# Relative-bias table matmuls and their evacuation moved behind the first Q/K projection group

A Trainium2 kernel in raw Bass, reviewed for correctness before it was run.

## The reference

~~~python
import jax, jax.numpy as jnp
from jax import lax
import numpy as np
D_MODEL = 1024
BATCH = 1
SEQ = 256
DEPTH = 1
HEAD_DIM = 64
ATT_GROUPS = ((128, 1), (512, 4), (2048, 16))
N_DIL = len(ATT_GROUPS)
HEADS_PER_GROUP = 4
N_ATT_HEADS = N_DIL * HEADS_PER_GROUP
ATT_W = N_ATT_HEADS * HEAD_DIM
ATT_OUT_W = HEADS_PER_GROUP * HEAD_DIM
BLK = 128
REL_BUCKETS = 32
REL_MAX_DIST = 2048
CHUNK = 128
GMLP_W = 768
GMLP_GROUPS = 12
GMLP_GD = GMLP_W // GMLP_GROUPS
N_BRANCH = 2
IN_W = 3 * ATT_W + 2 * GMLP_W + N_BRANCH * D_MODEL
N_EXPERTS = 32
TOP_K = 4
D_EXPERT = D_MODEL
SWIGLU_LIMIT = 7.0
SWIGLU_ALPHA = 1.702
MOE_BLK = 128
PLE_DIM = 256
EPS = 1e-6
kernel_name = "hybrid_dilated_gmlp_moe_block"
def _rmsnorm(x, g):
    xf = x.astype(jnp.float32)
    y = xf * lax.rsqrt(jnp.mean(xf * xf, axis=-1, keepdims=True) + EPS) * g.astype(jnp.float32)
    return y.astype(x.dtype)
def _t5_bucket(n):
    exact = REL_BUCKETS // 2
    nf = np.maximum(n, 1).astype(np.float32)
    large = exact + (np.log(nf / exact) / np.log(REL_MAX_DIST / exact) * (REL_BUCKETS - exact)).astype(np.int32)
    large = np.minimum(large, REL_BUCKETS - 1)
    return np.where(n < exact, n, large).astype(np.int32)
def _dilated_group(q, k, v, rel_bias_g, window, dilation):
    B, S, H, E = q.shape
    span = window // dilation
    unit = dilation * BLK
    Sp = -(-S // unit) * unit
    nb = Sp // unit
    def to_blocks(t):
        t = jnp.pad(t, ((0, 0), (0, Sp - S), (0, 0), (0, 0)))
        return t.reshape(B, nb, BLK, dilation, H, E)
    qb, kb, vb = to_blocks(q), to_blocks(k), to_blocks(v)
    def with_prev(t):
        prev = jnp.pad(t, ((0, 0), (1, 0), (0, 0), (0, 0), (0, 0), (0, 0)))[:, :-1]
        return jnp.concatenate([prev, t], axis=2)
    kk, vv = with_prev(kb), with_prev(vb)
    i = np.arange(BLK)[:, None]
    j = np.arange(2 * BLK)[None, :]
    dist = i + BLK - j
    band = (dist >= 0) & (dist <= span)
    bucket = _t5_bucket(np.clip(dist, 0, None) * dilation)
    bias = jnp.transpose(rel_bias_g[bucket], (2, 0, 1)).astype(jnp.float32)
    key_ok = (np.arange(nb)[:, None] * BLK + np.arange(2 * BLK)[None, :] - BLK) >= 0
    mask = jnp.asarray(band[None, :, :] & key_ok[:, None, :])
    logits = jnp.einsum('bnqrhe,bnkrhe->bnrhqk', qb, kk).astype(jnp.float32) * (E ** -0.5)
    logits = logits + bias[None, None, None]
    logits = jnp.where(mask[None, :, None, None], logits, -jnp.inf)
    m = jnp.max(logits, axis=-1, keepdims=True)
    w = jnp.exp(logits - m)
    den = jnp.sum(w, axis=-1)
    num = jnp.einsum('bnrhqk,bnkrhe->bnqrhe', w.astype(vv.dtype), vv).astype(jnp.float32)
    den_t = jnp.transpose(den, (0, 1, 4, 2, 3))
    lse = jnp.transpose(m[..., 0] + jnp.log(den), (0, 1, 4, 2, 3))
    out = (num / den_t[..., None]).reshape(B, Sp, H, E)[:, :S]
    lse = lse.reshape(B, Sp, H)[:, :S]
    return out, lse
def _dilated_attention(q, k, v, rel_bias):
    outs, lses = [], []
    for g, (window, dilation) in enumerate(ATT_GROUPS):
        o, l = _dilated_group(q[:, :, g], k[:, :, g], v[:, :, g],
                              rel_bias[:, g * HEADS_PER_GROUP:(g + 1) * HEADS_PER_GROUP], window, dilation)
        outs.append(o)
        lses.append(l)
    outs = jnp.stack(outs, axis=2)
    alpha = jax.nn.softmax(jnp.stack(lses, axis=2), axis=2)
    return jnp.sum(alpha[..., None] * outs, axis=2)
def _spatial_gating(u_raw, v_raw, ln_g, ln_b, w_s, b_s):
    B, S, _ = u_raw.shape
    zu = jax.nn.gelu(u_raw, approximate=False)
    zv = jax.nn.gelu(v_raw, approximate=False).astype(jnp.float32)
    mu = jnp.mean(zv, axis=-1, keepdims=True)
    var = jnp.mean(jnp.square(zv - mu), axis=-1, keepdims=True)
    vn = (zv - mu) * lax.rsqrt(var + EPS) * ln_g.astype(jnp.float32) + ln_b.astype(jnp.float32)
    vc = vn.reshape(B, S // CHUNK, CHUNK, GMLP_GROUPS, GMLP_GD)
    causal = jnp.asarray(np.tril(np.ones((CHUNK, CHUNK), np.float32)))
    w_c = w_s.astype(jnp.float32) * causal[None]
    mixed = jnp.einsum('gij,bcjgd->bcigd', w_c, vc) + b_s.astype(jnp.float32).T[None, None, :, :, None]
    return zu * mixed.reshape(B, S, GMLP_W).astype(zu.dtype)
def _moe(hn, w_router, b_router, w_gate_up, b_gate_up, w_down, b_down):
    B, S, D = hn.shape
    T = B * S
    xt = hn.reshape(T, D)
    logits = (xt @ w_router + b_router).astype(jnp.float32)
    top_val, top_idx = lax.top_k(logits, TOP_K)
    gate = jax.nn.softmax(top_val, axis=-1)
    A = T * TOP_K
    flat_e = top_idx.reshape(A).astype(jnp.int32)
    flat_tok = jnp.repeat(jnp.arange(T, dtype=jnp.int32), TOP_K)
    flat_gate = gate.reshape(A)
    order = jnp.argsort(flat_e)
    e_sorted = flat_e[order]
    counts = jnp.bincount(flat_e, length=N_EXPERTS).astype(jnp.int32)
    start = jnp.cumsum(counts) - counts
    blk_counts = (counts + MOE_BLK - 1) // MOE_BLK
    blk_end = jnp.cumsum(blk_counts)
    pad_start = (blk_end - blk_counts) * MOE_BLK
    rank = jnp.arange(A, dtype=jnp.int32) - start[e_sorted]
    dest = pad_start[e_sorted] + rank
    n_blocks = -(-A // MOE_BLK) + N_EXPERTS
    P = n_blocks * MOE_BLK
    slot_tok = jnp.full((P,), T, jnp.int32).at[dest].set(flat_tok[order])
    slot_gate = jnp.zeros((P,), jnp.float32).at[dest].set(flat_gate[order])
    block_expert = jnp.minimum(
        jnp.searchsorted(blk_end, jnp.arange(n_blocks, dtype=jnp.int32), side='right'), N_EXPERTS - 1)
    x_pad = jnp.concatenate([xt, jnp.zeros((1, D), xt.dtype)], axis=0)
    xb = x_pad[slot_tok].reshape(n_blocks, MOE_BLK, D)
    def expert_block(args):
        xe, e = args
        gu = xe @ w_gate_up[e] + b_gate_up[e]
        glu = jnp.minimum(gu[:, :D_EXPERT], SWIGLU_LIMIT)
        lin = jnp.clip(gu[:, D_EXPERT:], -SWIGLU_LIMIT, SWIGLU_LIMIT)
        act = glu * jax.nn.sigmoid(SWIGLU_ALPHA * glu) * (lin + 1.0)
        return act @ w_down[e] + b_down[e]
    yb = lax.map(expert_block, (xb, block_expert))
    y = yb.reshape(P, D) * slot_gate[:, None].astype(yb.dtype)
    out = jnp.zeros((T + 1, D), yb.dtype).at[slot_tok].add(y)[:T]
    return out.reshape(B, S, D)
def setup_inputs(seed: int = 0) -> dict:
    key = jax.random.key(seed)
    ks = jax.random.split(key, 24)
    f32 = jnp.float32
    nrm = lambda k, shape, s: jax.random.normal(k, shape, f32) * s
    L, D, E = DEPTH, D_MODEL, N_EXPERTS
    return {
        "x": nrm(ks[0], (BATCH, SEQ, D), 1.0),
        "p": nrm(ks[1], (DEPTH, BATCH, SEQ, PLE_DIM), 1.0),
        "g_mix": 1.0 + nrm(ks[2], (L, D), 0.05),
        "w_in": nrm(ks[3], (L, D, IN_W), D ** -0.5),
        "rel_bias": nrm(ks[4], (REL_BUCKETS, N_ATT_HEADS), 0.5),
        "w_att_out": nrm(ks[5], (L, ATT_OUT_W, D), ATT_OUT_W ** -0.5),
        "ln_v_g": 1.0 + nrm(ks[6], (L, GMLP_W), 0.05),
        "ln_v_b": nrm(ks[7], (L, GMLP_W), 0.02),
        "w_spatial": nrm(ks[8], (L, GMLP_GROUPS, CHUNK, CHUNK), CHUNK ** -0.5),
        "b_spatial": 1.0 + nrm(ks[9], (L, GMLP_GROUPS, CHUNK), 0.1),
        "w_gmlp_out": nrm(ks[10], (L, GMLP_W, D), GMLP_W ** -0.5),
        "w_out": nrm(ks[11], (L, D, D), D ** -0.5),
        "g_moe": 1.0 + nrm(ks[12], (L, D), 0.05),
        "w_router": nrm(ks[13], (L, D, E), D ** -0.5),
        "b_router": nrm(ks[14], (L, E), 0.01),
        "w_gate_up": nrm(ks[15], (L, E, D, 2 * D_EXPERT), D ** -0.5),
        "b_gate_up": nrm(ks[16], (L, E, 2 * D_EXPERT), 0.02),
        "w_down": nrm(ks[17], (L, E, D_EXPERT, D), D_EXPERT ** -0.5),
        "b_down": nrm(ks[18], (L, E, D), 0.02),
        "g_ple": 1.0 + nrm(ks[19], (L, D), 0.05),
        "w_ple_gate": nrm(ks[20], (L, D, D), D ** -0.5),
        "w_ple_proj": nrm(ks[21], (L, PLE_DIM, D), PLE_DIM ** -0.5),
        "g_final": 1.0 + nrm(ks[22], (D,), 0.05),
    }
def reference(x, p, g_mix, w_in, rel_bias, w_att_out, ln_v_g, ln_v_b, w_spatial, b_spatial,
              w_gmlp_out, w_out, g_moe, w_router, b_router, w_gate_up, b_gate_up, w_down, b_down,
              g_ple, w_ple_gate, w_ple_proj, g_final):
    B, S, D = x.shape
    splits = [int(c) for c in np.cumsum([ATT_W, ATT_W, ATT_W, GMLP_W, GMLP_W])]
    h = x
    for i in range(DEPTH):
        n1 = _rmsnorm(h, g_mix[i])
        z = n1 @ w_in[i]
        q, k, v, u_raw, v_raw, gate_logits = jnp.split(z, splits, axis=-1)
        hs = (B, S, N_DIL, HEADS_PER_GROUP, HEAD_DIM)
        att = _dilated_attention(q.reshape(hs), k.reshape(hs), v.reshape(hs), rel_bias)
        y_att = att.reshape(B, S, ATT_OUT_W).astype(h.dtype) @ w_att_out[i]
        y_gm = _spatial_gating(u_raw, v_raw, ln_v_g[i], ln_v_b[i], w_spatial[i], b_spatial[i]) @ w_gmlp_out[i]
        gates = jax.nn.sigmoid(gate_logits.reshape(B, S, N_BRANCH, D))
        merged = gates[:, :, 0] * y_att + gates[:, :, 1] * y_gm
        h = h + merged @ w_out[i]
        h = h + _moe(_rmsnorm(h, g_moe[i]), w_router[i], b_router[i], w_gate_up[i], b_gate_up[i],
                     w_down[i], b_down[i])
        ple_gate = jax.nn.sigmoid(_rmsnorm(h, g_ple[i]) @ w_ple_gate[i])
        h = h + ple_gate * (p[i] @ w_ple_proj[i])
    return _rmsnorm(h, g_final)
_drawn_inputs = setup_inputs
def setup_inputs(seed=0):
    import zlib
    import numpy as np
    out = dict(_drawn_inputs(seed))
    spreads = {}
    factors = {'ln_v_b': 3.908, 'b_gate_up': 5.944, 'b_down': 6.866, 'g_ple': 7.119}
    for name, (base, spread) in spreads.items():
        noise = np.random.default_rng([zlib.crc32(name.encode()), seed]).standard_normal(out[name].shape)
        drawn = base * np.exp(spread * noise) if base else spread * noise
        out[name] = __import__('jax').numpy.asarray(drawn.astype(out[name].dtype))
    for name, factor in factors.items():
        out[name] = (out[name] * factor).astype(out[name].dtype)
    return out
~~~

## The kernel before

This version passed the check below.

Parts that the change does not touch are left out, as marked.

~~~python
from contextlib import ExitStack
import concourse.bass as bass
import concourse.mybir as mybir
F32 = mybir.dt.float32
BF16 = mybir.dt.bfloat16
I32 = mybir.dt.int32
U32 = mybir.dt.uint32
ALU = mybir.AluOpType
ACT = mybir.ActivationFunctionType
AX = mybir.AxisListType
P = 128
D = 1024
KC = D // P
TB = 2
T = TB * P
HD = 64
SLOTS_PER_GROUP = 4
GROUPS = 3
HEADS = GROUPS * SLOTS_PER_GROUP
QKV = HEADS * HD
GM = 768
GMG = 12
UV0 = 3 * QKV
GATE0 = UV0 + 2 * GM
BLKN = 512
NB = D // BLKN
E = 32
TOP = 4
CAP = 64
PAIRS = E // 2
PASSES = T // CAP
BUCKETS = 32
SKEW = 384
EPS = 1e-6
BF16_ONE = 0x3F80
LIMIT = 7.0
ALPHA = 1.702
SLOT = 4096
RING = 8
EARLY = 6
ORDER = [0, 1, 2, 5, 6, 7, 3, 4]
LOADS = 12
UPL = 4
IDENT, TRIL, BEFORE, IOTA, CONSTS = 0, 128, 256, 384, 448
def in_widths():
    return [BLKN] * 4 + [QKV - BLKN] + [BLKN] * 7
def build(nc, ctx, a, out):
    def sb(name, shape, dt=F32):
        return ctx.enter_context(nc.sbuf_tensor(name, shape, dt))
    def sem(name):
        return ctx.enter_context(nc.semaphore(name))
# ... lines 52 to 74 left out
    ps = ctx.enter_context(nc.psum_tensor("ps", [P, 8, BLKN], F32))
# ... lines 76 to 86 left out
    gT = scratch[:, 0:1536].rearrange("p (c t) -> p c t", c=6)
    prob = stage[:, 0:1536].rearrange("p (b g s) -> p b g s", b=2, g=GROUPS)
    probT = stage[:, 1536:2304]
    sig = stage[:, 1024:2048].rearrange("p (b n) -> p b n", b=2)
    gated = stage[:, 2048:2560]
    ws_raw = stage[:, 0:1536].rearrange("p (g j) -> p g j", g=GMG)
    vals = stage[0:SLOTS_PER_GROUP, 1536:1536 + GROUPS * SKEW].rearrange("p (g u) -> p g u", g=GROUPS)
    xt_route = stage[:, 0:2048].rearrange("p (b c t) -> p b c t", b=TB, c=KC)
    raw_bgu = work[0:3 * E, 0:2 * D]
    uv = work[:, :].rearrange("p (b n) -> p b n", b=TB)
    onehot = late[0:BUCKETS + 1, 0:GROUPS * SKEW].rearrange("p (g u) -> p g u", g=GROUPS)
    wsT = late[:, :].rearrange("p (g i) -> p g i", g=GMG)
    lng, lnb = xn[:, 0, 0:GM], xn[:, 1, 0:GM]
    relb = tiny[0:BUCKETS + 1, 80:92]
    act = stage[:, 0:D]
    actT = stage[:, D:2 * D].rearrange("p (c t) -> p c t", c=KC)
# ... lines 103 to 127 left out
    skewed = nc.dram_tensor("skewed", [HEADS, P, SKEW], F32)
    def bank(k, n=1):
        return ps[:, k:k + n, :].rearrange("p b n -> p (b n)")
    w_out = a["w_out"][0].rearrange("(p c) n -> p c n", c=KC)
    w_gm = a["w_gmlp_out"][0].rearrange("(c p) n -> p c n", p=P)
# ... lines 133 to 149 left out
    x_in = [sem(f"x_in{b}") for b in range(TB)]
    const_in, bgu_in, ws_in, small_in, ln_in, gmoe_in, gfin_in, bdown_in, rel_in, skew_out, btab_in = (
        sem(n) for n in ("const_in", "bgu_in", "ws_in", "small_in", "ln_in", "gmoe_in", "gfin_in",
                         "bdown_in", "rel_in", "skew_out", "btab_in"))
    early_in = [sem(f"early_in{k}") for k in range(EARLY)]
    moe_in = [sem(f"moe_in{k}") for k in range(RING)]
    moe_free = sem("moe_free")
    ple_in = [sem(f"ple_in{k}") for k in range(3)]
    dve_step, act_step = sem("dve_step"), sem("act_step")
    ones_ready, bgu_ready, merged_ready = sem("ones_ready"), sem("bgu_ready"), sem("merged_ready")
    vals_done, vals_ready = sem("vals_done"), sem("vals_ready")
    sq_done, xn_ready, xT_done, xT_ready = sem("sq_done"), sem("xn_ready"), sem("xT_done"), sem("xT_ready")
    xT_ready2 = sem("xT_ready2")
# ... lines 163 to 185 left out
    G_V, G_UV, G_GA, G_GB = 6, 10, 16, 20
    UNITS = TB * SLOTS_PER_GROUP
# ... lines 188 to 204 left out
    def _(sp):
# ... lines 206 to 208 left out
        for k in range(n_early):
# ... lines 210 to 212 left out
            if k == 2:
                sp.wait_ge(vals_ready, 1)
                for g in range(GROUPS):
                    sp.dma_start(skewed[g * SLOTS_PER_GROUP:(g + 1) * SLOTS_PER_GROUP, :, :],
                                 vals[:, g, :].unsqueeze(1).to_broadcast([SLOTS_PER_GROUP, P, SKEW])).then_inc(
                        skew_out, 16)
            if k == 4:
                sp.wait_ge(skew_out, 16 * GROUPS)
                sp.dma_start(btab, bass.AP(skewed, P - 1, [[SKEW - 1, P], [P * SKEW, HEADS], [1, T]])).then_inc(
                    btab_in, 16)
        def moe_load(m, expert_pair):
# ... lines 224 to 292 left out
    def _(eng):
# ... lines 294 to 299 left out
        eng.dma_start(cols[:, 0, :], a["g_mix"][0].rearrange("(p c) -> p c", c=KC)).then_inc(const_in, 16)
        eng.dma_start(onehot, a["onehot_const"]).then_inc(rel_in, 16)
        eng.dma_start(relb[0:BUCKETS, :], a["rel_bias"]).then_inc(rel_in, 16)
        def mean_square(k, src, junk):
            eng.activation(junk, src, ACT.Square, scale=D ** -0.5, accum_out=mean_sq[:, k:k + 1]).then_inc(sq_done, 1)
# ... lines 305 to 329 left out
            if 1 <= u < 7:
                g = u - 1
                if g == 0:
                    eng.wait_ge(bgu_ready, 1)
                evac(G_UV + g, uv[:, g % TB, g // TB * BLKN:(g // TB + 1) * BLKN], BLKN)
            eng.wait_ge(pT_done, u + 1)
            if u:
                eng.wait_ge(pv_done, u)
            eng.activation(probT[:, 0:3 * nk], bank(5, 2)[:, 0:3 * nk], ACT.Copy).then_inc(pT_ready, 1)
        eng.wait_ge(proj_free, G_GA)
        for b in range(TB):
            eng.activation(uv[:, b, GM:], uv[:, b, GM:], ACT.Gelu, accum_out=ln_sum[:, b:b + 1]).then_inc(gelu_done, 1)
        for b in range(TB):
            eng.activation(uv[:, b, 0:GM], uv[:, b, 0:GM], ACT.Gelu).then_inc(gelu_done, 1)
        eng.wait_ge(pv_done, UNITS)
        eng.activation(attT.rearrange("p c t -> p (c t)"), bank(7), ACT.Copy).then_inc(att_ready, 1)
        for k in range(4):
            if k >= 2:
                eng.wait_ge(y_read, k - 1)
            evac(G_GA + k, sig[:, k % 2, :], BLKN, ACT.Sigmoid)
        for k in range(4):
            if k == 2:
                eng.wait_ge(gT_done, 1)
                eng.activation(gT.rearrange("p c t -> p (c t)"), bank(3, 3), ACT.Copy).then_inc(gT_ready, 1)
            eng.wait_ge(y_read, 4 + k - 1)
            evac(G_GB + k, sig[:, k % 2, :], BLKN, ACT.Sigmoid)
        for b in range(TB):
            eng.wait_ge(mT_done, b + 1)
            eng.activation(xt_tb[:, b, :, :].rearrange("p c t -> p (c t)"), bank(2 * b, 2), ACT.Copy).then_inc(
                mT_ready, 1)
        def norm_and_transpose(k0):
            for b in range(TB):
                eng.wait_ge(h_ready, b + 1)
                mean_square(k0 + b, h[:, b, :], xn[:, b, :])
        norm_and_transpose(2)
        for b in range(TB):
            eng.wait_ge(xT_done, 2 + b)
            eng.activation(xt_route[:, b, :, :].rearrange("p c t -> p (c t)"), bank(2 * b, 2), ACT.Copy).then_inc(
                xT_ready, 1)
        eng.wait_ge(top_sub, TB)
        eng.activation(top_e, top_e, ACT.Exp).then_inc(top_exp, 1)
        eng.wait_ge(gatesT_done, 1)
        eng.activation(gatesT.rearrange("p b t -> p (b t)"), bank(7)[0:E, 0:T], ACT.Copy).then_inc(gatesT_ready, 1)
        def gathered(pair, q):
            eng.wait_ge(xg_done, pair + 1)
            eng.activation(xt_tb[:, q, :, :].rearrange("p c t -> p (c t)"), bank(6, 2), ACT.Copy).then_inc(xg_ready, 1)
        gathered(0, 0)
        eng.wait_ge(count_ready, 1)
        n = eng.value_load(count[0:1, 0:1], min_val=PAIRS // 2, max_val=PASSES * PAIRS // 2)
        with eng.Fori(0, n) as i:
            for q in range(2):
                pair = 2 * i + q
                for s in range(2):
                    eng.wait_ge(glu_ready, pair * 2 + (s + 1))
                    eng.activation(sigm[:, s, :], glu[:, s, :], ACT.Sigmoid, scale=ALPHA).then_inc(sig_ready, 1)
                gathered(pair + 1, 1 - q)
                eng.wait_ge(sgT_done, pair + 1)
                eng.activation(selgT.rearrange("p b t -> p (b t)"), bank(2)[:, 0:T], ACT.Copy).then_inc(sgT_ready, 1)
                for s in range(2):
                    eng.wait_ge(aT_done, pair * 2 + (s + 1))
                    eng.activation(actT[:, 4 * s:4 * s + 4, :].rearrange("p c t -> p (c t)"), bank(s),
                                   ACT.Copy).then_inc(aT_ready, 1)
                eng.wait_ge(moe_free, pair * LOADS + (RING + LOADS))
                eng.activation(ysb, bank(4, 2), ACT.Copy).then_inc(y_ready, 1)
        for b in range(TB):
            eng.wait_ge(comb_added, n * 4 + 2)
            mean_square(4 + b, h[:, b, :], xn[:, b, :])
        for b in range(TB):
            eng.wait_ge(xT_done, 4 + b)
            for c in range(KC // 2):
                eng.activation(xt_tb[:, b, c, :], bank(2 * b + c // 4)[:, (c % 4) * P:(c % 4 + 1) * P], ACT.Identity,
                               scale=cols[:, 1, c:c + 1]).then_inc(xT_ready, 1)
        for b in range(TB):
            eng.wait_ge(pg_done, b + 1)
            eng.activation(stage[:, b * D:(b + 1) * D], bank(2 * b, 2), ACT.Sigmoid).then_inc(pg_sig, 1)
        for b in range(TB):
            eng.wait_ge(hsum, b + 1)
            mean_square(6 + b, h[:, b, :], xn[:, b, :])
    @block.vector
    def _(eng):
        steps = [0]
        def link(ins):
            steps[0] += 1
            ins.then_inc(dve_step, 1)
            eng.wait_ge(dve_step, steps[0])
        def normalise(k, dst, src, by=None):
            eng.wait_ge(rstd_ready, k + 1)
            if by is None:
                return eng.tensor_scalar(dst, src, rstd[:, k:k + 1], None, ALU.mult)
            return eng.scalar_tensor_tensor(out=dst, in0=src, scalar=rstd[:, k:k + 1], in1=by, op0=ALU.mult,
                                            op1=ALU.mult)
        link(eng.memset(relb[BUCKETS:BUCKETS + 1, :], 1.0))
        eng.memset(ones[:, :], 1.0).then_inc(ones_ready, 1)
        for b in range(TB):
            normalise(b, xn[:, b, :], h[:, b, :]).then_inc(xn_ready, 1)
        eng.wait_ge(vals_done, 1)
        eng.tensor_copy(vals, ps[0:SLOTS_PER_GROUP, 4:7, 0:SKEW]).then_inc(vals_ready, 1)
        eng.wait_ge(xT_done, 1)
        for c in range(KC // 2, KC):
            eng.tensor_scalar(xt_all[:, c, :], bank(c // 2)[:, c % 2 * T:(c % 2 + 1) * T], cols[:, 0, c:c + 1], None,
                              ALU.mult).then_inc(xT_ready2, 1)
        eng.wait_ge(ws_in, 32)
        eng.wait_ge(const_in, 32)
        eng.tensor_tensor(wsT, ws_raw,
                          tril_t.unsqueeze(1).to_broadcast([P, GMG, P]), ALU.mult).then_inc(ws_ready, 1)
        eng.wait_ge(bgu_in, 48)
        link(eng.tensor_copy(bias_gu[:, :], raw_bgu))
        for k in (1, 2):
            for r in range(k, 3):
                rows = slice(E * r, E * (r + 1))
                link(eng.tensor_tensor(work[rows, 0:2 * D], work[rows, 0:2 * D], bias_gu[rows, :], ALU.subtract))
                last = eng.tensor_copy(bias_gu[rows, :], work[rows, 0:2 * D])
                if (k, r) != (2, 2):
                    link(last)
        last.then_inc(bgu_ready, 1)
        eng.wait_ge(btab_in, 16)
        for u in range(UNITS):
            s, b, kb = unit(u)
            nk, off, w = kb * P, (TB - kb) * P, prob[:, u % 2, :, 0:kb * P]
            eng.wait_ge(qk_done, u + 1)
            if u >= 2:
                eng.wait_ge(pT_done, u - 1)
            eng.scalar_tensor_tensor(out=w, in0=bank(3, 2)[:, 0:3 * T].rearrange("p (g s) -> p g s", g=GROUPS)[
                :, :, 0:nk], scalar=HD ** -0.5, in1=btab[:, s::SLOTS_PER_GROUP, off:off + nk], op0=ALU.mult,
                op1=ALU.add).then_inc(qk_read, 1)
            eng.wait_ge(qk_read, u + 1)
            link(eng.tensor_reduce(row_max[:, u:u + 1], w, AX.XY, ALU.max))
            eng.tensor_scalar(neg_max[:, u:u + 1], row_max[:, u:u + 1], -1.0, None, ALU.mult).then_inc(nm_ready, 1)
            eng.wait_ge(exp_done, u + 1)
            link(eng.reciprocal(rden[:, u:u + 1], den[:, u:u + 1]))
            eng.tensor_scalar(w, w, rden[:, u:u + 1], None, ALU.mult).then_inc(prob_ready, 1)
        eng.wait_ge(ln_in, 32)
        eng.wait_ge(pT_done, UNITS)
        for b in range(TB):
            v = uv[:, b, GM:]
            eng.wait_ge(gelu_done, b + 1)
            link(eng.tensor_scalar(ln_nm[:, b:b + 1], ln_sum[:, b:b + 1], -1.0 / GM, None, ALU.mult))
            link(eng.tensor_scalar(v, v, ln_nm[:, b:b + 1], None, ALU.add))
            eng.tensor_tensor_reduce(stage[:, 0:GM], v, v, 1.0, 0.0, ALU.mult, ALU.add,
                                     ln_ss[:, b:b + 1]).then_inc(ln_sq, 1)
            eng.wait_ge(ln_root, b + 1)
            link(eng.scalar_tensor_tensor(out=v, in0=v, scalar=ln_rstd[:, b:b + 1], in1=lng, op0=ALU.mult,
                                          op1=ALU.mult))
            ins = eng.tensor_tensor(v, v, lnb, ALU.add)
            ins.then_inc(vn_ready, 1)
        eng.wait_ge(vn_ready, 2)
        for k in range(4):
            n, b = k // TB, k % TB
            eng.wait_ge(proj_free, G_GA + k + 1)
            eng.wait_ge(y_done, k + 1)
            eng.tensor_tensor(xn[:, b, n * BLKN:(n + 1) * BLKN], bank(3 + k % 2), sig[:, k % 2, :],
                              ALU.mult).then_inc(y_read, 1)
        eng.wait_ge(mixed_done, 1)
        eng.wait_ge(ws_in, 32)
        eng.wait_ge(gelu_done, 4)
        for b in range(TB):
            v = uv[:, b, GM:].rearrange("p (g d) -> p g d", g=GMG)
            mixed = bank(3, 3).rearrange("p (g b d) -> p g b d", g=GMG, b=TB)[:, :, b, :]
            eng.tensor_tensor(v, mixed, bs[:, :].unsqueeze(2).to_broadcast([P, GMG, HD]), ALU.add).then_inc(
                mixed_read, 1)
            eng.wait_ge(mixed_read, b + 1)
            eng.tensor_tensor(uv[:, b, GM:], uv[:, b, GM:], uv[:, b, 0:GM], ALU.mult).then_inc(g_ready, 1)
        for k in range(4):
            n, b = k // TB, k % TB
            m = xn[:, b, n * BLKN:(n + 1) * BLKN]
            eng.wait_ge(proj_free, G_GB + k + 1)
            eng.wait_ge(y_done, 4 + k + 1)
            if k == 0:
                eng.wait_ge(y_read, 4)
            eng.tensor_tensor(gated, bank(6 + k % 2), sig[:, k % 2, :], ALU.mult).then_inc(y_read, 1)
            eng.wait_ge(y_read, 4 + k + 1)
            eng.tensor_tensor(m, m, gated, ALU.add).then_inc(merged_ready, 1)
            eng.wait_ge(merged_ready, k + 1)
        for b in range(TB):
            eng.wait_ge(wo_done, b + 1)
            eng.tensor_tensor(h[:, b, :], h[:, b, :], bank(4 + 2 * b, 2), ALU.add).then_inc(h_ready, 1)
            if b == 0:
                eng.wait_ge(gmoe_in, 16)
            eng.wait_ge(h_ready, b + 1)
            normalise(2 + b, xn[:, b, :], h[:, b, :], gain[:, :]).then_inc(xn_ready, 1)
        eng.wait_ge(small_in, 80)
        for b in range(TB):
            eng.wait_ge(rt_done, b + 1)
            link(eng.tensor_tensor(logits[:, b, :], bank(4 + b)[:, 0:E], brout, ALU.add))
            link(eng.max(top_v[:, b, :], logits[:, b, :]))
            link(eng.max_index(top_i[:, b, :], top_v[:, b, :], logits[:, b, :]))
        for b in range(TB):
            ins = eng.tensor_scalar(top_e[:, b, :], top_v[:, b, 0:TOP], top_v[:, b, 0:1], None, ALU.subtract)
            ins.then_inc(top_sub, 1)
        for b in range(TB):
            link(eng.tensor_tensor(chosen[:, b, :, :], iota[:, 0:E].unsqueeze(1).to_broadcast([P, TOP, E]),
                                   top_i[:, b, 0:TOP].unsqueeze(2).to_broadcast([P, TOP, E]), ALU.is_equal))
        eng.tensor_reduce(mask, chosen.rearrange("p b k e -> p b e k"), AX.X, ALU.add).then_inc(mask_ready, 1)
        eng.wait_ge(top_exp, 1)
        link(eng.tensor_reduce(top_s, top_e, AX.X, ALU.add))
        link(eng.reciprocal(top_r, top_s))
        link(eng.tensor_tensor(top_g, top_e, top_r.unsqueeze(2).to_broadcast([P, TB, TOP]), ALU.mult))
        for b in range(TB):
            link(eng.tensor_tensor(weighted[:, b, :, :], chosen[:, b, :, :],
                                   top_g[:, b, :].unsqueeze(2).to_broadcast([P, TOP, E]), ALU.mult))
        eng.tensor_reduce(gates, weighted.rearrange("p b k e -> p b e k"), AX.X, ALU.add).then_inc(gates_ready, 1)
        eng.wait_ge(rank_done, 1)
        eng.wait_ge(mask_ready, 1)
        ranks = bank(6)[:, 0:2 * E].rearrange("p (b e) -> p b e", b=TB)
        link(eng.scalar_tensor_tensor(out=rank1, in0=ranks, scalar=1.0, in1=mask, op0=ALU.add, op1=ALU.mult))
        eng.memset(rank_of[:, :, PASSES * E:], -1.0).then_inc(dve_step, 1)
        eng.memset(gate_of[:, :, PASSES * E:], 0.0).then_inc(dve_step, 1)
        steps[0] += 2
        for r in range(PASSES):
            steps[0] += 1
            eng.tensor_scalar(rank_of[:, :, r * E:(r + 1) * E], rank1, -1.0 - CAP * r, None, ALU.add).then_inc(
                dve_step, 1)
        eng.wait_ge(gates_ready, 1)
        for r in range(PASSES):
            steps[0] += 1
            eng.tensor_copy(gate_of[:, :, r * E:(r + 1) * E], gates).then_inc(dve_step, 1)
        eng.wait_ge(dve_step, steps[0])
        def select(pair, q):
            r2 = rank_of[:, :, bass.ds(pair * 2, 2)].unsqueeze(3).to_broadcast([P, TB, 2, CAP])
            g2 = gate_of[:, :, bass.ds(pair * 2, 2)].unsqueeze(3).to_broadcast([P, TB, 2, CAP])
            io = iota.unsqueeze(1).unsqueeze(1).to_broadcast([P, TB, 2, CAP])
            s4 = sel[:, q, :, :].rearrange("p b (e s) -> p b e s", e=2)
            g4 = selg[:, q, :, :].rearrange("p b (e s) -> p b e s", e=2)
            eng.tensor_tensor(s4, io, r2, ALU.is_equal).then_inc(sel_ready, 1)
            eng.wait_ge(sel_ready, pair * 2 + 1)
            eng.tensor_tensor(g4, s4, g2, ALU.mult).then_inc(sel_ready, 1)
        select(0, 0)
        totals = bank(6)[:, 2 * E:3 * E]
        link(eng.tensor_reduce(fullest, totals, AX.X, ALU.max))
        for r in range(1, PASSES):
            link(eng.tensor_scalar(passes[:, r:r + 1], fullest, float(CAP * r), PAIRS / 2, ALU.is_gt, ALU.mult))
        link(eng.tensor_reduce(passes[:, 0:1], passes[:, 1:PASSES], AX.X, ALU.add))
        eng.tensor_scalar(count[:, :], passes[:, 0:1], PAIRS / 2, None, ALU.add).then_inc(count_ready, 1)
        for b in (1, 0):
            eng.wait_ge(bd_done, TB - b)
            eng.tensor_tensor(h[:, b, :], h[:, b, :], bank(2 if b else 4, 2), ALU.add).then_inc(comb_added, 1)
        eng.wait_ge(count_ready, 1)
        n = eng.value_load(count[0:1, 0:1], min_val=PAIRS // 2, max_val=PASSES * PAIRS // 2)
        with eng.Fori(0, n) as i:
            for q in range(2):
                pair = 2 * i + q
                select(pair + 1, 1 - q)
                for s in range(2):
                    k = pair * 2 + (s + 1)
                    if s == 0:
                        eng.wait_ge(gu_half, pair + 1)
                    else:
                        eng.wait_ge(moe_free, pair * LOADS + (RING + 2 * UPL))
                    eng.tensor_scalar(glu[:, s, :], bank(s), LIMIT, None, ALU.min).then_inc(glu_ready, 1)
                    eng.tensor_scalar(lin[:, s, :], bank(2 + s), LIMIT, -LIMIT, ALU.min, ALU.max).then_inc(
                        lin_ready, 1)
                    eng.wait_ge(glu_ready, k)
                    eng.wait_ge(lin_ready, k)
                    eng.scalar_tensor_tensor(out=lin[:, s, :], in0=lin[:, s, :], scalar=1.0, in1=glu[:, s, :],
                                             op0=ALU.add, op1=ALU.mult).then_inc(mix_ready, 1)
                    eng.wait_ge(mix_ready, k)
                    eng.wait_ge(sig_ready, k)
                    eng.tensor_tensor(act[:, s * BLKN:(s + 1) * BLKN], lin[:, s, :], sigm[:, s, :],
                                      ALU.mult).then_inc(act_ready, 1)
                for b in (1, 0):
                    eng.wait_ge(comb_done, pair * 2 + (2 - b))
                    eng.wait_ge(comb_added, pair * 2 + (3 - b))
                    eng.tensor_tensor(h[:, b, :], h[:, b, :], bank(2 if b else 6, 2), ALU.add).then_inc(
                        comb_added, 1)
        eng.wait_ge(comb_added, n * 4 + 2)
        for b in range(TB):
            normalise(4 + b, xn[:, b, :], h[:, b, :]).then_inc(xn_ready, 1)
        for b in range(TB):
            eng.wait_ge(xT_done, 4 + b)
            for c in range(KC // 2, KC):
                eng.tensor_scalar(xt_tb[:, b, c, :], bank(2 * b + c // 4)[:, (c % 4) * P:(c % 4 + 1) * P],
                                  cols[:, 1, c:c + 1], None, ALU.mult).then_inc(xT_ready2, 1)
        eng.wait_ge(pp_done, 1)
        eng.wait_ge(gfin_in, 16)
        for b in range(TB):
            eng.wait_ge(pg_sig, b + 1)
            link(eng.tensor_tensor(stage[:, b * D:(b + 1) * D], stage[:, b * D:(b + 1) * D], bank(4 + 2 * b, 2),
                                   ALU.mult))
            eng.tensor_tensor(h[:, b, :], h[:, b, :], stage[:, b * D:(b + 1) * D], ALU.add).then_inc(hsum, 1)
        for b in range(TB):
            normalise(6 + b, xn[:, b, :], h[:, b, :], gain[:, :]).then_inc(out_ready, 1)
    @block.tensor
    def _(eng):
        def early(k):
            eng.wait_ge(early_in[k % EARLY], 16 * (k // EARLY + 1))
            return early_slot(k)
        eng.wait_ge(const_in, 32)
        for b in range(TB):
            eng.wait_ge(xn_ready, b + 1)
            for c in range(KC):
                last = eng.transpose(bank(c // 2)[:, c % 2 * T + b * P:c % 2 * T + (b + 1) * P], xn[:, b, c::KC], ident)
        last.then_inc(xT_done, 1)
        eng.wait_ge(rel_in, 32)
        eng.wait_ge(ones_ready, 1)
        for g in range(GROUPS):
            last = eng.matmul(bank(4 + g)[0:SLOTS_PER_GROUP, 0:SKEW],
                              relb[:, g * SLOTS_PER_GROUP:(g + 1) * SLOTS_PER_GROUP], onehot[:, g, :], start=True,
                              stop=True)
        last.then_inc(vals_done, 1)
        def group(g):
            if g >= 3:
                eng.wait_ge(proj_free, g - 2)
            else:
                eng.wait_ge(xT_ready, KC // 2)
                eng.wait_ge(xT_ready2, KC // 2)
            return bank(g % 3)
        for g in range(G_V):
            w, o = early(L_QK + g // 2), group(g)
            for f in range(2):
                c0 = (g % 2 * 2 + f) * P
                for c in range(KC):
                    last = eng.matmul(o[:, f * T:(f + 1) * T], w[:, c, c0:c0 + P], xt_all[:, c, :], start=c == 0,
                                      stop=c == KC - 1)
            last.then_inc(proj_done, 1)
        def rows(g, load, c0=0, n=BLKN, b=0):
            w, o = early(load), group(g)
            for c in range(KC):
                last = eng.matmul(o[:, 0:n], xt_all[:, c, b * P:(b + 1) * P], w[:, c, c0:c0 + n], start=c == 0,
                                  stop=c == KC - 1)
            last.then_inc(proj_done, 1)
        def unit_logits(u):
            s, b, kb = unit(u)
            eng.wait_ge(proj_free, G_V)
            if u:
                eng.wait_ge(qk_read, u)
            for g in range(GROUPS):
                hd = g * SLOTS_PER_GROUP + s
                r = slice(HD * (hd % 2), HD * (hd % 2 + 1))
                last = eng.matmul(bank(3, 2)[:, g * T:g * T + kb * P], qkT[r, hd // 2, b * P:(b + 1) * P],
                                  qkT[r, 6 + hd // 2, 0:kb * P], start=True, stop=True)
            last.then_inc(qk_done, 1)
        def unit_transpose(u):
            s, b, kb = unit(u)
            eng.wait_ge(prob_ready, u + 1)
            if u:
                eng.wait_ge(pT_ready, u)
            for g in range(GROUPS):
                for k in range(kb):
                    o = (g * kb + k) * P
                    last = eng.transpose(bank(5, 2)[:, o:o + P], prob[:, u % 2, g, k * P:(k + 1) * P], ident)
            last.then_inc(pT_done, 1)
        def unit_values(u):
            s, b, kb = unit(u)
            eng.wait_ge(pT_ready, u + 1)
            eng.wait_ge(proj_free, G_UV)
            o = bank(7)[HD * (s % 2):HD * (s % 2 + 1), s // 2 * T + b * P:s // 2 * T + (b + 1) * P]
            for g in range(GROUPS):
                for k in range(kb):
                    hd, t = g * SLOTS_PER_GROUP + s, (g * kb + k) * P
                    last = eng.matmul(o, vsb[:, k, hd * HD:(hd + 1) * HD], probT[:, t:t + P],
                                      start=g == 0 and k == 0, stop=g == GROUPS - 1 and k == kb - 1)
            last.then_inc(pv_done, 1)
        unit_logits(0)
        for g in range(4):
            rows(G_V + g, L_V + g // 2, 0, BLKN if g < 2 else QKV - BLKN, g % TB)
        unit_transpose(0)
        for u in range(1, UNITS):
            unit_logits(u)
            if u < 7:
                rows(G_UV + u - 1, L_UV + (u - 1) // TB, b=(u - 1) % TB)
            else:
                rows(G_GA, L_GA, b=0)
            unit_values(u - 1)
            unit_transpose(u)
        unit_values(UNITS - 1)
        def attention_out(k):
            n, b = k // TB, k % TB
            w = early(L_ATT)
            eng.wait_ge(att_ready, 1)
            if k >= 2:
                eng.wait_ge(y_read, k - 1)
            for c in range(2):
                last = eng.matmul(bank(3 + k % 2), attT[:, c, b * P:(b + 1) * P], w[:, c, n * BLKN:(n + 1) * BLKN],
                                  start=c == 0, stop=c == 1)
            last.then_inc(y_done, 1)
        def gmlp_out(k):
            n, b = k // TB, k % TB
            eng.wait_ge(gT_ready, 1)
            if k >= 2:
                eng.wait_ge(y_read, 4 + k - 1)
            for c in range(6):
                w = early(L_GM + c // 3)
                last = eng.matmul(bank(6 + k % 2), gT[:, c, b * P:(b + 1) * P],
                                  w[:, c % 3, n * BLKN:(n + 1) * BLKN], start=c == 0, stop=c == 5)
            last.then_inc(y_done, 1)
        for k in range(4):
            if k:
                rows(G_GA + k, L_GA + k // TB, b=k % TB)
            if k % 2:
                attention_out(k - 1)
                attention_out(k)
        eng.wait_ge(ws_ready, 1)
        eng.wait_ge(vn_ready, TB)
        eng.wait_ge(y_read, 4)
        for g in range(GMG):
            last = eng.matmul(bank(3, 3)[:, g * P:(g + 1) * P], wsT[:, g, :],
                              uv[:, :, GM + g * HD:GM + (g + 1) * HD], start=True, stop=True)
        last.then_inc(mixed_done, 1)
        rows(G_GB, L_GB, b=0)
        rows(G_GB + 1, L_GB, b=1)
        for b in range(TB):
            eng.wait_ge(g_ready, b + 1)
            eng.wait_ge(mixed_read, TB)
# ... lines 733 to 770 left out
        eng.wait_ge(mask_ready, 1)
        eng.matmul(bank(6)[:, 0:E], before, mask[:, 0, :], start=True, stop=True).then_inc(moe_free, RING)
        eng.matmul(bank(6)[:, E:2 * E], ones[:, :], mask[:, 0, :], start=True, stop=False)
        eng.matmul(bank(6)[:, E:2 * E], before, mask[:, 1, :], start=False, stop=True)
        eng.matmul(bank(6)[:, 2 * E:3 * E], ones[:, :], mask[:, 0, :], start=True, stop=False)
        eng.matmul(bank(6)[:, 2 * E:3 * E], ones[:, :], mask[:, 1, :], start=False, stop=True).then_inc(rank_done, 1)
        eng.wait_ge(gates_ready, 1)
        for b in range(TB):
# ... lines 779 to 782 left out
        for b in (1, 0):
            for n in range(NB):
                last = eng.matmul(bank((2 if b else 4) + n), gatesT[:, b, :], bdown[:, n * BLKN:(n + 1) * BLKN],
                                  start=True, stop=True)
            last.then_inc(bd_done, 1)
        def gather(pair, q):
# ... lines 789 to 797 left out
        with eng.Fori(0, n) as i:
            for q in range(2):
# ... lines 800 to 805 left out
                def both(o, x, w, cw, n0, stop):
                    for e in range(2):
                        r = slice(CAP * e, CAP * (e + 1))
                        last = eng.matmul(o[r, :], x[:, r], w[e][:, cw, n0:n0 + BLKN], start=False, stop=stop,
                                          skip_group_check=True)
                        yield last
                eng.wait_ge(comb_added, pair * 2 + 1)
                eng.wait_ge(xg_ready, pair + 1)
                for k in range(4):
                    eng.matmul(bank(k), pick[:, bass.ds((i % (PAIRS // 2)) * (2 * P) + q * P, P)],
                               bias_gu[:, k * BLKN:(k + 1) * BLKN], start=True, stop=False, skip_group_check=True)
                for j in range(UPL):
                    w = [arrived(2 * j + e) for e in range(2)]
# ... lines 819 to 838 left out
                for j in range(2):
                    w = [arrived(2 * (UPL + j) + e) for e in range(2)]
                    eng.wait_ge(aT_ready, pair * 2 + (j + 1))
                    for c in range(4):
                        for k in range(NB):
                            first = j == 0 and c == 0
                            for e in range(2):
                                r = slice(CAP * e, CAP * (e + 1))
                                last = eng.matmul(bank(4 + k)[r, :], actT[:, 4 * j + c, r],
                                                  w[e][:, c, k * BLKN:(k + 1) * BLKN], start=first,
                                                  stop=j == 1 and c == 3, skip_group_check=True)
                                if c == 3 and k == NB - 1:
                                    last.then_inc(moe_free, 1)
# ... lines 852 to 854 left out
                for b in (1, 0):
                    for k in range(NB):
                        last = eng.matmul(bank((2 if b else 6) + k), selgT[:, b, :], ysb[:, k * BLKN:(k + 1) * BLKN],
                                          start=True, stop=True)
                    last.then_inc(comb_done, 1)
        eng.wait_ge(ple_in[0], 16)
# ... lines 861 to 885 left out
def constants():
# ... lines 887 to 891 left out
    table[:, IOTA:IOTA + CAP] = np.arange(CAP)
    onehot = np.zeros((BUCKETS + 1, GROUPS, SKEW), np.float32)
    exact = BUCKETS // 2
    for g, (window, dilation) in enumerate(((128, 1), (512, 4), (2048, 16))):
        for u in range(SKEW):
            dist = T - 1 - u
            if dist < 0 or dist > window or dist % dilation:
                onehot[BUCKETS, g, u] = -(2.0 ** 100)
                continue
            nf = np.maximum(np.int64(dist), 1).astype(np.float32)
            large = exact + (np.log(nf / exact) / np.log(2048 / exact) * (BUCKETS - exact)).astype(np.int32)
            onehot[dist if dist < exact else min(int(large), BUCKETS - 1), g, u] = 1.0
    pick = np.zeros((3, E, PAIRS, 2, CAP), np.float32)
    for e in range(E):
        pick[:, e, e // 2, e % 2, :] = 1.0
    return {"table_const": table, "onehot_const": onehot,
            "pick_const": pick.reshape(3 * E, PAIRS * P).astype(np.uint16) * np.uint16(BF16_ONE)}
_INS = ["x", "p", "g_mix", "w_in", "rel_bias", "w_att_out", "ln_v_g", "ln_v_b", "w_spatial", "b_spatial",
        "w_gmlp_out", "w_out", "g_moe", "w_router", "b_router", "w_gate_up", "b_gate_up", "w_down", "b_down",
        "g_ple", "w_ple_gate", "w_ple_proj", "g_final"]
def kernel(**inputs):
# ... lines 913 to 924 left out
    for name, a in list({k: inputs[k] for k in _INS}.items()) + list(constants().items()):
        a = _np.ascontiguousarray(a)
        arrays[f"in_{name}"] = a
        aps[name] = nc.dram_tensor(f"in_{name}", a.shape, _mybir.dt.from_np(a.dtype), kind="ExternalInput").ap()
    out = nc.dram_tensor("out_0", (1, T, D), _mybir.dt.float32, kind="ExternalOutput").ap()
# ... lines 930 to 934 left out
~~~

## The change

The change takes the relative-bias product (`relb` times `onehot`) off the path between the input transposes and the first projection. TensorE now runs it inside `relative_bias()`, after projection group 0. VectorE evacuates its half of the transposed activations first and copies `vals` out of PSUM afterwards. Projections should start sooner, while the bias table still reaches `skewed` and `btab` in time for the first attention unit.

~~~diff
--- before.py
+++ after.py
@@ -421,14 +421,14 @@
         link(eng.memset(relb[BUCKETS:BUCKETS + 1, :], 1.0))
         eng.memset(ones[:, :], 1.0).then_inc(ones_ready, 1)
         for b in range(TB):
             normalise(b, xn[:, b, :], h[:, b, :]).then_inc(xn_ready, 1)
-        eng.wait_ge(vals_done, 1)
-        eng.tensor_copy(vals, ps[0:SLOTS_PER_GROUP, 4:7, 0:SKEW]).then_inc(vals_ready, 1)
         eng.wait_ge(xT_done, 1)
         for c in range(KC // 2, KC):
             eng.tensor_scalar(xt_all[:, c, :], bank(c // 2)[:, c % 2 * T:(c % 2 + 1) * T], cols[:, 0, c:c + 1], None,
                               ALU.mult).then_inc(xT_ready2, 1)
+        eng.wait_ge(vals_done, 1)
+        eng.tensor_copy(vals, ps[0:SLOTS_PER_GROUP, 4:7, 0:SKEW]).then_inc(vals_ready, 1)
         eng.wait_ge(ws_in, 32)
         eng.wait_ge(const_in, 32)
         eng.tensor_tensor(wsT, ws_raw,
                           tril_t.unsqueeze(1).to_broadcast([P, GMG, P]), ALU.mult).then_inc(ws_ready, 1)
@@ -618,23 +618,26 @@
             eng.wait_ge(xn_ready, b + 1)
             for c in range(KC):
                 last = eng.transpose(bank(c // 2)[:, c % 2 * T + b * P:c % 2 * T + (b + 1) * P], xn[:, b, c::KC], ident)
         last.then_inc(xT_done, 1)
-        eng.wait_ge(rel_in, 32)
-        eng.wait_ge(ones_ready, 1)
-        for g in range(GROUPS):
-            last = eng.matmul(bank(4 + g)[0:SLOTS_PER_GROUP, 0:SKEW],
-                              relb[:, g * SLOTS_PER_GROUP:(g + 1) * SLOTS_PER_GROUP], onehot[:, g, :], start=True,
-                              stop=True)
-        last.then_inc(vals_done, 1)
         def group(g):
             if g >= 3:
                 eng.wait_ge(proj_free, g - 2)
             else:
                 eng.wait_ge(xT_ready, KC // 2)
                 eng.wait_ge(xT_ready2, KC // 2)
             return bank(g % 3)
+        def relative_bias():
+            eng.wait_ge(rel_in, 32)
+            eng.wait_ge(ones_ready, 1)
+            for g in range(GROUPS):
+                last = eng.matmul(bank(4 + g)[0:SLOTS_PER_GROUP, 0:SKEW],
+                                  relb[:, g * SLOTS_PER_GROUP:(g + 1) * SLOTS_PER_GROUP], onehot[:, g, :], start=True,
+                                  stop=True)
+            last.then_inc(vals_done, 1)
         for g in range(G_V):
+            if g == 1:
+                relative_bias()
             w, o = early(L_QK + g // 2), group(g)
             for f in range(2):
                 c0 = (g % 2 * 2 + f) * P
                 for c in range(KC):
~~~

## The check

The check is the build for the chip, then a run in the instruction-level simulator with its race detector on. The run must end, and the outputs must be finite and agree with the reference within bounds. The ways it can end:

A. it passes
B. a data race: two accesses to the same memory (SBUF, PSUM or DRAM) that nothing orders, a PSUM bank conflict among them
C. a semaphore race: a wait that different increments can meet, or an increment or clear that is not ordered with a wait and can change what the wait sees
D. deadlock or hang: instructions wait on each other for ever, whether the build finds the cycle, the simulator stops, or the run times out
E. NaN or inf turns up in an output or on the way
F. wrong values: finite, but they differ from the reference by more than the check allows
G. a read of memory that was never written or still holds another tile's data, or an access out of bounds
H. the build refuses the kernel: no space, an operand or instruction that the hardware rules do not allow, or a check of the builder such as low-precision accumulation
I. the chip stops the program with an error

## The review, before the run

**Deadlock.** Group 0 waits for `early_in[0]`, `xT_ready` and `xT_ready2`. None of these now depends on `vals_done`, because VectorE runs the four `xT_ready2` operations first. SP issues early load k before its `if k == 2` block, since the hidden lines 210-212 are the only place in the loop body for that load. Group 0 therefore has its weights before SP blocks on `vals_ready`. `relative_bias()` needs only `rel_in` 32 and `ones_ready` 1, both produced early. No cycle is visible.

**Counts.** `vals_done` and `vals_ready` still receive one increment each. `xT_ready2` still reaches 4, and `proj_done` gets one increment per group. These are safe.

**SBUF aliases.**
- `onehot` and `wsT` share `late`. VectorE still waits for `vals_done` before writing `wsT`. Safe.
- `vals` (stage columns 1536 to 2687) overlaps `probT`. ACT writes `probT` only after `pT_done`, which follows `prob_ready`, `btab_in` and `skew_out`. Safe.
- `ws_raw` covers stage columns 0 to 1535 and does not overlap `vals`.
- `relb` in `tiny` is now read later. Its visible writers come before that read. A hidden reuse of those columns is a small risk.

**PSUM banks 0 to 3.** The transposes fill banks 0 to 3, and both evacuations are awaited in `group(0)`. Projection groups rotate over banks 0 to 2, so they do not meet the bias product in banks 4 to 6.

**PSUM banks 4 to 6.** This is the place that deserves the least trust. The `vals` copy reads `ps[0:4, 4:7, 0:384]` on VectorE. The next TensorE write to bank 4 is `unit_logits(0)`. For g = 2 it writes `bank(3, 2)[:, 512:512 + kb * P]`, which is bank 4 from column 0, at least 128 columns on all partitions. It overlaps the copy on partitions 0 to 3.

Before the change the copy stood ahead of the `xT_ready2` operations in VectorE's in-order stream. TensorE's `eng.wait_ge(xT_ready2, KC // 2)` therefore also covered the copy. Now the copy follows all four increments, and that wait says nothing about it.

The other candidate edges are these:
- `unit_logits(0)` waits only `eng.wait_ge(proj_free, G_V)`, and its `qk_read` wait is skipped at u = 0. `proj_free` is incremented by ACT's evacuations of the six Q/K groups. The visible ACT waits on later VectorE work are `bgu_ready` (at u = 1) and those after it. Lines 305 to 329 are hidden, but Q/K evacuation has no apparent reason to wait for the `vals` copy.
- SP waits for `vals_ready` after issuing load 2. If `L_QK` is 0, Q/K uses loads 0, 1 and 2, all issued before that wait. Load 3 does follow it, but it is first awaited by `rows(G_V, L_V, ...)`, after `unit_logits(0)`.
- `unit_transpose(0)` writes bank 5 and `unit_transpose(1)` is the first to write bank 6, both after `prob_ready`, which follows the copy. Only bank 4 is exposed.

In time the gap is wide. Groups 1 to 5 put 80 matmuls between the bias product and unit 0, while the copy moves 1152 elements per partition. Values would probably be right. An order-based race detector, however, sees a VectorE read and a TensorE write of the same bank with no edge between them. The Trainium skill's PSUM page says the hardware neither arbitrates nor stalls such a pair and wants the bank guarded by a semaphore. A `vals_ready` wait before `unit_logits(0)` would close it.

**Numerics and legality.** The operands, shapes and start/stop flags are unchanged. Nothing new is uninitialised.

The remaining chance of a pass rests on a hidden ACT wait or on a detector that looks only at overlap in time.

A 0.25, B 0.67, C 0.02, D 0.03, E 0.005, F 0.01, G 0.005, H 0.005, I 0.005

Forecast: B.

## The result

The version failed with a data race.

~~~text
PsumBankConflict: PSUM bank conflict (core 0): PE WRITE(ps) and the earlier DVE READ(ps) both use PSUM bank 4, partitions 0-31, and nothing orders them: the earlier instruction is DVE instruction #9 and engine PE is only synchronized with DVE instructions through #8. Two engines may not access one 2048-byte PSUM bank within the same 32-partition quadrant at the same time, reads included and whether or not their bytes overlap (here partitions 0-3 on DVE and 0-127 on PE): the bank is one single-ported RAM per partition and the hardware does not arbitrate. On trn2 the NEFF runs to completion and NRT reports TRAINIUM_NC_ERROR_TYPE_PSUM_COLLISION (NRT_EXEC_COMPLETED_WITH_ERR, code 1004), a colliding read can return corrupted data and a colliding Activation or DVE write is mostly dropped; measured for every pairing of a PE write, an Activation read or write and a DVE read or write in one block, clean across quadrants and across banks. Order the two with a semaphore wait, or put them on different banks. (neuron-cc's scheduler fences such pairs, in a pass concourse does not run; Tile serializes the accesses to each PSUM bank.)
Prior Instruction I-693 : DVE TensorCopy wait:S[vals_done]>=1 out=[dt.float32@stage_set+1536:[[3072, 4], [1, 1152]]] in=[dt.float32@ps_set+2048:[[4096, 4], [512, 3], [1, 384]]]  update:S[vals_ready]++1
Current Instruction I-1236 :  PE Matmult out=[dt.float32@ps_set+2048:[[4096, 128], [1, 128]]] in=[dt.float32@ring_set+30208:[[32768, 64], [1, 128]], dt.float32@ring_set+28672:[[32768, 64], [1, 128]]] start_tensor_calc=True stop_tensor_calc=True tile_size=(64, 128) tile_position=(0, 0)  update:S[qk_done]++1
~~~

## The repair

A later version passed the same check. Against the failing version:

~~~diff
--- before.py
+++ after.py
@@ -649,18 +649,20 @@
             for c in range(KC):
                 last = eng.matmul(o[:, 0:n], xt_all[:, c, b * P:(b + 1) * P], w[:, c, c0:c0 + n], start=c == 0,
                                   stop=c == KC - 1)
             last.then_inc(proj_done, 1)
         def unit_logits(u):
             s, b, kb = unit(u)
             eng.wait_ge(proj_free, G_V)
             if u:
                 eng.wait_ge(qk_read, u)
+            else:
+                eng.wait_ge(vals_ready, 1)
             for g in range(GROUPS):
                 hd = g * SLOTS_PER_GROUP + s
                 r = slice(HD * (hd % 2), HD * (hd % 2 + 1))
                 last = eng.matmul(bank(3, 2)[:, g * T:g * T + kb * P], qkT[r, hd // 2, b * P:(b + 1) * P],
                                   qkT[r, 6 + hd // 2, 0:kb * P], start=True, stop=True)
             last.then_inc(qk_done, 1)
         def unit_transpose(u):
             s, b, kb = unit(u)
             eng.wait_ge(prob_ready, u + 1)
~~~

## Why

The fault is a lost ordering edge, not a wrong value or count. VectorE's `eng.tensor_copy(vals, ps[0:SLOTS_PER_GROUP, 4:7, 0:SKEW])` reads banks 4, 5 and 6 on partitions 0 to 3. TensorE's `unit_logits(0)` later writes bank 4 again.

The address follows from the code. The output is `bank(3, 2)[:, g * T:g * T + kb * P]` with T = 256. For g = 0 and g = 1 the columns start at 0 and 256, in bank 3. For g = 2 they start at 512, which is column 0 of bank 4. The tool shows that write as `ps_set+2048` (4 banks of 512 elements), 128 columns wide on 128 partitions. It carries the `qk_done` increment, so it is the last of the three matmuls.

The unit must be unit 0. Every later unit waits for `qk_read`, which VectorE increments after the copy in its own stream.

The message's instruction numbers can be counted from VectorE's stream. Two memsets are #1 and #2, two `normalise` calls are #3 and #4, and the four `xT_ready2` operations are #5 to #8. The moved copy is #9. Before its first projection, TensorE waits in `group` with `eng.wait_ge(xT_ready2, KC // 2)`, which covers VectorE through #8. That is exactly the reach the tool reports.

In the old order the copy was #5 and the `xT_ready2` operations were #6 to #9. The same wait therefore covered the copy without naming it. Moving the copy behind those operations took that cover away.

`unit_logits(0)` itself waited only for `eng.wait_ge(proj_free, G_V)`. The report shows that this and TensorE's other waits up to that point carry nothing past #8. That includes whatever the omitted ACT and SP lines contribute.

The VectorE move could not simply be left out. Suppose the copy had stayed first on VectorE. TensorE would wait for `xT_ready2` in group 0, ahead of `relative_bias()`. VectorE would wait for `vals_done`, ahead of the `xT_ready2` operations. Each would hold what the other needs (not run).

The repair adds two lines to `unit_logits`:

- `else:`
- `eng.wait_ge(vals_ready, 1)`

`vals_ready` is incremented by the copy itself, so the wait passes only when the read of bank 4 has completed. This cures the fault: a real edge now runs from the reader to the next writer. Nothing is silenced, and no other line changes.

The wait adds no cycle. On TensorE, `relative_bias()` stands before `unit_logits(0)`, and the copy needs only `vals_done` and VectorE work that is already finished. The shown increments give `vals_ready` a final value of 1, and SP's wait for the same value does not consume it.

Banks 5 and 6 needed no new wait. `unit_transpose(0)` waits for `prob_ready`, which VectorE increments after the copy.

The evidence does not settle whether the two accesses ever overlapped in time. The message reports missing order, not wrong data. The passing run of the repaired version shows that no further fault of this change remained for the check to find.

## On a chip

The hazard is real on a chip: the Trainium skill's PSUM page says a TensorE write and a VectorE read of one bank and quadrant at the same time raise `PSUM_COLLISION` and mostly give the reader wrong data. By the code, the 80 matmuls of Q/K groups 1 to 5 stand between the bias product and `unit_logits(0)`, so the short copy would very likely be finished by then. Nothing shown measures that gap on hardware.

## The review in hindsight

The forecast, B, was right, and the bank, the two instructions and the repair match what followed. The deciding step was to ask what the unchanged wait had covered before the move: "TensorE's `eng.wait_ge(xT_ready2, KC // 2)` therefore also covered the copy", and then "that wait says nothing about it". The tool's "only synchronized with DVE instructions through #8" is the same statement in numbers.

The second useful step was to test each other candidate edge, namely `proj_free`, `qk_read`, the early loads and `prob_ready`. That left only bank 4 exposed and only unit 0 as the writer.

The review rested its 0.25 for a pass on a wait hidden in the left-out ACT lines or on a detector that looks only at overlap in time. That reserve was fair, and the report shows those lines carried no such edge. No real flaw stands out.

## What to carry to other kernels

When an instruction moves within an in-order engine stream, list the waits elsewhere that named a later instruction of that stream, because each of them may also have ordered the moved one. An instruction placed behind its old cover needs another edge, such as a semaphore wait, that reaches it before another engine next touches its PSUM bank within the same 32-partition quadrant, even if much work lies between. Work out the bank number of every slice of a multi-bank view: here only the third slice of `bank(3, 2)` reached a bank whose read was not yet ordered.
